# A change to a kernel

A Trainium2 kernel in raw Bass. Each change is traced through the code before it is run; then its result is given, and at the end why.

## The inputs

From the reference program:

~~~python
D_MODEL = 1024
BATCH = 1
SEQ = 256
DEPTH = 2
N_HEADS = 16
QK_NOPE_DIM = 64
QK_ROPE_DIM = 32
QK_DIM = QK_NOPE_DIM + QK_ROPE_DIM
V_HEAD_DIM = 64
Q_LORA_RANK = 384
KV_LORA_RANK = 256
ROPE_THETA = 10000.0
Q_BLOCK = 128
HYENA_WIDTH = 1024
HYENA_ORDER = 2
SHORT_CONV_WIDTH = 3
FILTER_EMB_DIM = 33
FILTER_HIDDEN = 64
DECAY_TARGET = 1e-2
FAST_DECAY_PCT = 0.3
SLOW_DECAY_PCT = 1.5
N_EXPERTS = 16
EC_CAPACITY_FACTOR = 2
EXPERT_FF = 1408
N_BRANCHES = 2
RMS_EPS = 1e-6
COL_Q = 0
COL_KV = COL_Q + Q_LORA_RANK
COL_KROPE = COL_KV + KV_LORA_RANK
COL_HYENA = COL_KROPE + QK_ROPE_DIM
COL_GATE = COL_HYENA + (HYENA_ORDER + 1) * HYENA_WIDTH
IN_COLS = COL_GATE + N_BRANCHES * D_MODEL
kernel_name = "hybrid_mla_hyena_ec_moe_encoder"
~~~

The reference program's inputs, by name, type and shape:

~~~text
x: float32 [1, 256, 1024]
norm1_w: float32 [2, 1024]
w_in: float32 [2, 1024, 5792]
q_a_norm_w: float32 [2, 384]
w_q_b: float32 [2, 384, 1536]
kv_a_norm_w: float32 [2, 256]
w_kv_b: float32 [2, 256, 2048]
q_norm_w: float32 [2, 96]
k_norm_w: float32 [2, 96]
short_conv_w: float32 [2, 3, 3072]
short_conv_b: float32 [2, 3072]
filt_w1: float32 [2, 33, 64]
filt_b1: float32 [2, 64]
filt_freq1: float32 [2, 64]
filt_w2: float32 [2, 64, 64]
filt_b2: float32 [2, 64]
filt_freq2: float32 [2, 64]
filt_w3: float32 [2, 64, 2048]
filt_skip: float32 [2, 2, 1024]
w_attn_branch: float32 [2, 1024, 1024]
w_hyena_branch: float32 [2, 1024, 1024]
w_out: float32 [2, 1024, 1024]
norm2_w: float32 [2, 1024]
router_w: float32 [2, 1024, 16]
expert_w_gate: float32 [2, 16, 1024, 1408]
expert_w_up: float32 [2, 16, 1024, 1408]
expert_w_down: float32 [2, 16, 1408, 1024]
~~~

## The kernel

This version passes the check below. Parts that the changes do not touch are left out, as marked.

~~~python
from contextlib import ExitStack
import concourse.bass as bass
from concourse import mybir
F32 = mybir.dt.float32
ALU = mybir.AluOpType
ACT = mybir.ActivationFunctionType
AX = mybir.AxisListType
ds = bass.ds
P = 128
D, S, DEPTH = 1024, 256, 2
SB, DB = S // P, D // P
NH, NOPE, ROPE, VD = 16, 64, 32, 64
QK = NOPE + ROPE
HALF = ROPE // 2
QR, KVR = 384, 256
LAT = QR + ROPE + KVR
QB, KVB = QR // P, KVR // P
E, FF = 16, 1408
CAP = 2 * S // E
GROUP = P // CAP
NG = E // GROUP
CT = P // CAP
FB = 3
FT = FB * P
NF_TILES = FF // P
TILES = [[FB * j + b for j in range(CT) if FB * j + b < NF_TILES] for b in range(FB)]
QW = [min(FT, FF - FT * j) for j in range(CT)]
ROWS_LAST = CAP * len(TILES[FB - 1])
NF = 384
HW = 512
EPS = 1e-6
FREE = 1
X_FREE = 3
UNIT = DB * 512
NU, RING, RING_UNITS = 17, 5, 14
SLOT_AT = (0, 4096, 9984, 14080, 18176)
SLOT = DB * FF
M1AT = 8192
M2AT = M1AT + DB * LAT
IA = 6
UP_TAIL = IA - (DB - IA)
A_COLS = IA * FF
GBU = 2 * SLOT - A_COLS
SPARE = NF_TILES * D + A_COLS - 12 * 1024 - DB * S - 3072 + 256
def unit_slot(n):
    return (n + 4) % RING
def uT_block(b):
    return b // 4 % 3 * DB + b // 12 * 4 + b % 4
UNITS_IN_SLOT = [sum(unit_slot(n) == s for n in range(RING_UNITS)) for s in range(RING)]
C_ID = 0
C_COS = P
C_SIN = C_COS + SB * HALF
C_IOTA = C_SIN + SB * HALF
C_ONES = C_IOTA + P
C_EPS = C_ONES + 1
C_SUM = C_EPS + 1
C_F = C_SUM + E
C_IF = C_F + SB * NF
C_FEAT = C_IF + 3 * S
C_N = C_FEAT + S
KSC = QR + KVR
TWO_PI = 6.283185307179586
TWO_PI_PARTS = (6.28125, 0.0019350051879882812, 3.0199159795074593e-07)
ROUND = 12582912.0
PI_BELOW = 3.1415925
V_N1, V_QA, V_KVA = 0, DB, DB + QB
V_CW = V_KVA + KVB
V_CB = V_CW + 3 * 24
V_SKIP = V_CB + 24
V_FB1 = V_SKIP + 16
V_N = V_FB1 + 4
W_N2, W_RT = 0, DB
EP = 32
W_N = DB + DB * EP
def build(nc, x, vecs, fvecs, qkw_in, consts_in, decay_in, w_lat, w_q_b, units_in,
          filt12, filt3, w_ga, w_gbu, w_down, out):
    with ExitStack() as ctx:
        def sb(name, cols):
            return ctx.enter_context(nc.sbuf_tensor(name, [P, cols], F32))
        def sem(name):
            return ctx.enter_context(nc.semaphore(name))
        ring = sb("ring", 2 * SLOT)
        region = sb("region", 12 * 1024 + SPARE + DB * S + 3072)
        R = region[:, 0:12 * 1024]
        aT_t = region[:, 12 * 1024 + SPARE:12 * 1024 + SPARE + DB * S]
        W = region[:, 12 * 1024 + SPARE + DB * S:12 * 1024 + SPARE + DB * S + 3072]
        xt = sb("x", SB * D)
# ... lines 88 to 93 left out
        small = sb("small", 344)
        ps_t = ctx.enter_context(nc.psum_tensor("ps", [P, 8, 512], F32))
        def bank(b, n=512, off=0, rows=P, row0=0):
            return ps_t[row0:row0 + rows, b, off:off + n]
        ident = cst[:, C_ID:C_ID + P]
        x3 = xt[:, :].rearrange("p (b d) -> p b d", b=SB)
        xnT = xnT_t[:, :].rearrange("p (i s) -> p i s", i=DB)
        xn2 = xnT_t[:, :].rearrange("p (b d) -> p b d", b=SB)
        uT = uT_t[:, :].rearrange("p (c s) -> p c s", s=S)
        aT = aT_t[:, :].rearrange("p (i s) -> p i s", s=S)
# ... lines 104 to 122 left out
        qkT = W[:, 2048:3072].rearrange("p (t c) -> p t c", t=2)
        decay = region[:, 12 * 1024:12 * 1024 + 2048].rearrange("p (b c) -> p b c", b=SB)
        hflt = W[:, 2048:3072].rearrange("p (b c) -> p b c", b=SB)
        yT_t = W[:, 0:1536].rearrange("p (b c) -> p b c", b=3)
# ... lines 127 to 142 left out
        lgT = uT_t[:, 4096:4096 + S]
        work = uT_t[0:E, 4352:4352 + S]
        rank = uT_t[0:E, 4608:4608 + S]
        picked = uT_t[0:E, 4864:4864 + S]
        ptok = uT_t[0:E, 5120:5120 + S]
        top8 = uT_t[0:E, 5376:5384]
        aff = uT_t[:, 5400:5400 + SB * E].rearrange("p (b e) -> p b e", b=SB)
        pos = uT_t[:, 5440:5440 + SB * E].rearrange("p (b e) -> p b e", b=SB)
        ones = cst[:, C_ONES:C_ONES + 1]
        n1 = small[:, 0:4]
        lr = small[:, 4:12]
        r2 = small[:, 340:344]
        ssqk = small[:, 12:76]
        rqk = small[:, 76:140]
        kr = small[:, 140:204].rearrange("p (b t c) -> p b t c", b=SB, t=2)
        krA = small[:, 204:268].rearrange("p (b t c) -> p b t c", b=SB, t=2)
        kss = small[:, 268:270]
        nmax = small[:, 270:274]
        rsum = small[:, 274:278]
        n2 = small[:, 278:282]
        lmax = small[:, 282:286]
        kt = small[:, 286:288]
        n2b = small[:, 336:338]
        hsum, hinv, hskip = small[:, 288:304], small[:, 304:320], small[:, 320:336]
        krB = uT_t[:, 2600:2664].rearrange("p (b t c) -> p b t c", b=SB, t=2)
        qsq_rows = uT_t[:, 3072:6144].rearrange("p (r c) -> p r c", c=QK)
        ksq_rows = aT_t[:, :].rearrange("p (r c) -> p r c", c=NOPE)
        pos_flat = uT_t[:, 5440:5440 + SB * E]
        sg_early = [ring[:, M1AT + i * 512:M1AT + (i + 1) * 512] for i in range(3)]
        sg_early.append(region[:, 12 * 1024 + 2048:12 * 1024 + 2560])
        m1 = ring[:, M1AT:M2AT].rearrange("p (i c) -> p i c", i=DB)
        m2 = ring[:, M2AT:M2AT + QB * NH * QK].rearrange("p (i c) -> p i c", i=QB)
        def unit(n):
            if n >= RING_UNITS:
                return R[:, (n - RING_UNITS) * UNIT:(n - RING_UNITS + 1) * UNIT]
            a = SLOT_AT[unit_slot(n)]
            return ring[:, a:a + UNIT]
        def unit8(n):
            return unit(n).rearrange("p (i c) -> p i c", i=DB)
        wkv = unit(0).rearrange("p (i c) -> p i c", i=KVB)
        wg_a = (ring[:, GBU:2 * SLOT], region[:, NF_TILES * D:NF_TILES * D + A_COLS])
        wg_b = ring[:, 0:SLOT - A_COLS]
        wg = [[a[:, i * FF:(i + 1) * FF] for i in range(IA)] + [wg_b[:, i * FF:(i + 1) * FF] for i in range(DB - IA)]
              for a in wg_a]
        wgbu = ring[:, 0:GBU]
        wu = [ring[:, SLOT - A_COLS + i * FF:SLOT - A_COLS + (i + 1) * FF] for i in range(DB)]
        wd = R[:, 0:NF_TILES * D].rearrange("p (r d) -> p r d", r=NF_TILES)
        names = """one_dve consts_in dft_in vec_in fvec_in qkw_in filt_in decay_in wqb_in wgbu_in wu_tail_in out_done
        norm1_rms r_dve r2_dve xT_psum xw_dve xw_act r_psum xnT_dve lat_psum lat_rms lat_ready latT_psum latT_dve latT_act
        filt_psum arg_dve sin_act q_psum q_act kv_psum kv_dve ksq_act qkss_dve qkrms_act qw_pool kw_pool rqk_dve qkr_pool qkw_scaled qk_ready
        proj_psum conv_act conv_dve
        qkT_psum qkT_act score_psum max_dve exp_act p_dve pT_psum pT_dve pv_psum oT_act
        f3_psum h_dve habs_act habs_pool dft_psum hsum_psum spec_dve swap_act
        zT_psum z_act zf_psum prod_dve shift_act yf_dve y_psum post_dve
        gate_psum branch_psum sig_act merged_dve
        wout_psum xmid_dve norm2_rms xn2_act xn2T_psum xn2T_dve xn2T_act lgT_psum lgT_dve lg_psum lmax_dve lexp_act
        aff_dve affT_psum pos_dve pos_psum
        pick_dve xs_psum xs_dve gsel_dve gselT_psum gselT_act gate_a gate_done up_done sil_act hid_dve hT_psum hT_dve
# ... lines 201 to 210 left out
        def _(sp):
            for L in range(DEPTH):
                def unit_is_used(n):
                    if n == 0:
                        sp.wait_ge(s["kv_psum"], (L + 1) * 8)
                    elif n < 7:
                        sp.wait_ge(s["proj_psum"], L * 24 + 4 * n)
                    elif n < 15 and (n - 7) % 4 < 2:
                        sp.wait_ge(s["gate_psum"], L * 8 + (4 if n < 11 else 8))
                    elif n < 15:
                        sp.wait_ge(s["branch_psum"], L * 8 + (4 if n < 11 else 8))
                    else:
                        sp.wait_ge(s["wout_psum"], L * 4 + 2 * (n - 14))
                if L == 0:
                    for t in range(SB):
                        sp.dma_start(x3[:, t], x[0, t * P:(t + 1) * P]).then_inc(x_in[t], 16)
                else:
                    sp.wait_ge(s["post_dve"], L * 4 + FREE)
                    sp.dma_start(vec[:, :], vecs[L]).then_inc(s["vec_in"], 16)
                sp.wait_ge(s["up_done"], L * E + FREE)
                for k in range(2):
                    cols = slice(DB * LAT // 2 * k, DB * LAT // 2 * (k + 1))
                    sp.dma_start(ring[:, M1AT + cols.start:M1AT + cols.stop], w_lat[L, :, cols]).then_inc(wlat_in[k], 16)
                sp.dma_start(unit(1), units_in[L, 1]).then_inc(unit_in[unit_slot(1)], 16)
                sp.dma_start(m2, w_q_b[L].rearrange("(i p) c -> p i c", p=P)).then_inc(s["wqb_in"], 16)
                sp.dma_start(unit(0), units_in[L, 0]).then_inc(unit_in[unit_slot(0)], 16)
                sp.dma_start(qkw[:, :], qkw_in[ds(L, 1), :].to_broadcast([P, 2 * QK])).then_inc(s["qkw_in"], 16)
                if L == 0:
                    sp.dma_start(cst[:, C_F:C_N], consts_in[:, C_F:C_N]).then_inc(s["dft_in"], 16)
                sp.wait_ge(s["xs_dve"], L * NG + FREE)
                sp.dma_start(fvec[:, :], fvecs[L]).then_inc(s["fvec_in"], 16)
                def load_gate_a(e):
                    sp.dma_start(wg_a[e % 2], w_ga[L * E + e]).then_inc(wga_in[e % 2], 16)
                def load_gate_b_up(e):
                    sp.dma_start(wgbu, w_gbu[L * E + e]).then_inc(s["wgbu_in"], 16)
                def load_gate_b_up_first(k):
                    cols = (slice(0, SLOT_AT[2]), slice(SLOT_AT[2], GBU))[k]
                    sp.dma_start(wgbu[:, cols], w_gbu[L * E, :, cols]).then_inc(s["wgbu_in"], 16)
                def load_gate_b_up_last(e):
                    for cols, arrived in ((slice(0, A_COLS), "wgbu_in"), (slice(A_COLS, 2 * SLOT - A_COLS), "wu_tail_in")):
                        sp.dma_start(wgbu[:, cols], w_gbu[L * E + e, :, cols]).then_inc(s[arrived], 16)
                def load_down(e):
                    sp.dma_start(R[:, 0:NF_TILES * D], w_down[L * E + e]).then_inc(wd_in[0], 16)
                def load_down_block(e, b, arrived):
                    cols = slice(CT * D * b, CT * D * b + len(TILES[b]) * D)
                    sp.dma_start(R[:, cols], w_down[L * E + e, :, cols]).then_inc(arrived, 16)
                for n in range(2, RING_UNITS):
                    if n == 3:
                        sp.wait_ge(s["q_psum"], (L + 1) * 6)
                    if n >= RING:
                        unit_is_used(n - RING)
                    sp.dma_start(unit(n), units_in[L, n]).then_inc(unit_in[unit_slot(n)], 16)
                for k, (reader, count) in enumerate((("prod_dve", 2), ("prod_dve", 4), ("yf_dve", 4))):
                    sp.wait_ge(s[reader], L * 4 + count)
                    sp.dma_start(unit(RING_UNITS + k), units_in[L, RING_UNITS + k]).then_inc(late_in[k], 16)
                unit_is_used(9)
                unit_is_used(10)
                load_gate_a(0)
                unit_is_used(11)
                unit_is_used(12)
                load_gate_b_up_first(0)
                unit_is_used(13)
                load_gate_b_up_first(1)
                for b in range(FB):
                    unit_is_used(RING_UNITS + b)
                    load_down_block(0, b, wd_in[0])
                sp.wait_ge(s["lgT_psum"], L + 1)
                sp.wait_ge(s["norm2_rms"], L + 1)
                load_gate_a(1)
                for e in range(1, E):
                    if e < E - 1:
                        sp.wait_ge(s["gate_a"], L * E + e)
                        load_gate_a(e + 1)
                    sp.wait_ge(s["up_done"], L * E + e + FREE)
                    (load_gate_b_up if e < E - 1 else load_gate_b_up_last)(e)
                    sp.wait_ge(s["o_psum"], L * E + e + FREE)
                    if e < E - 1:
                        load_down(e)
                    else:
                        for b in range(FB):
                            load_down_block(e, b, wd_in[b])
            sp.wait_ge(s["x_dve"], DEPTH * E * 4 + X_FREE)
# ... lines 293 to 323 left out
        def _(pe):
            mm = nc.tensor.matmul
            tp = nc.tensor.transpose
            def unit_arrived(L, n):
                if n >= RING_UNITS:
                    pe.wait_ge(late_in[n - RING_UNITS], 16 * (L + 1))
                else:
                    pe.wait_ge(unit_in[unit_slot(n)], 16 * (L * UNITS_IN_SLOT[unit_slot(n)] + n // RING + 1))
            for n in ("gate_done", "up_done", "o_psum"):
                pe.sem_inc(s[n], FREE)
            for L in range(DEPTH):
                pe.wait_ge(s["consts_in"], 16)
                for k in range(4):
# ... lines 337 to 341 left out
                    for i in range(4 * c, 4 * c + 4):
                        m = tp(bank(i // 2, P, i % 2 * S + t * P), x3[:, t, i * P:(i + 1) * P], ident)
                    if t == 1:
                        m.then_inc(s["xT_psum"], 1)
                def xw_arrived(i):
                    if i == 4:
                        pe.wait_ge(s["xw_dve"], L + 1)
                    else:
                        pe.wait_ge(s["xw_act"], 3 * L + (1, 2, None, 3)[i // 2])
                for t in range(SB):
                    for i in range(DB):
                        if t == 0 and i % 4 == 0:
                            pe.wait_ge(wlat_in[i // 4], 16 * (L + 1))
                        if t == 0 and i % 2 == 0:
                            xw_arrived(i)
                        mm(bank(4 + 2 * t, QR + ROPE), xw[:, i, t * P:(t + 1) * P], m1[:, i, 0:QR + ROPE],
                           start=i == 0, stop=i == DB - 1)
                    for i in range(DB):
                        m = mm(bank(5 + 2 * t, KVR), xw[:, i, t * P:(t + 1) * P], m1[:, i, QR + ROPE:LAT],
                               start=i == 0, stop=i == DB - 1)
                    if t == 0:
# ... lines 363 to 369 left out
                def next_block():
                    b = next(blocks)
                    n, j = 1 + b // 4, b % 4
                    if j == 0:
                        unit_arrived(L, n)
                    if b >= 2:
                        pe.wait_ge(s["conv_dve"], L * 24 + b - 1)
                    half_block(b, 0)
                    def rest():
                        half_block(b, 1).then_inc(s["proj_psum"], 1)
                    return rest
                def half_block(b, k):
                    n, j = 1 + b // 4, b % 4
                    for i in range(4 * k, 4 * k + 4):
                        m = mm(bank(b % 2, S), unit8(n)[:, i, j * P:(j + 1) * P], xnT[:, i],
                               start=i == 0, stop=i == DB - 1)
                    return m
# ... lines 387 to 397 left out
                mm(bank(7, S), w12[0:33, 0:P], cst[0:33, C_FEAT:C_FEAT + S],
                   start=True, stop=True).then_inc(s["filt_psum"], 1)
                pe.wait_ge(s["wqb_in"], 16 * (L + 1))
                pe.wait_ge(s["latT_dve"], 2 * (L + 1))
                pe.wait_ge(s["latT_act"], L + 1)
                for g in range(6):
# ... lines 404 to 410 left out
                    if g == 1:
                        pe.wait_ge(s["consts_in"], 16)
                        pe.wait_ge(s["sin_act"], 2 * L + 1)
                        mm(bank(7, S), w12[:, 64:64 + P], h1T, start=True, stop=True).then_inc(s["filt_psum"], 1)
                unit_arrived(L, 0)
                for g in range(8):
# ... lines 417 to 427 left out
                def next_gates():
                    i, g = next(gates)
                    if i == 0:
                        n = 7 + g
                        unit_arrived(L, n)
                    elif i >= 2 and g == 0:
                        pe.wait_ge(s["sig_act"], L * 8 + i)
                    gate_product(i, g, bank(7 if i else 2, S, g * S))
                def gate_product(i, g, dst):
                    for k in range(DB):
                        m = mm(dst, unit8(7 + 4 * (i // 4) + g)[:, k, i % 4 * P:(i % 4 + 1) * P], xnT[:, k],
                               start=k == 0, stop=k == DB - 1)
                    if g == 1:
                        m.then_inc(s["gate_psum"], 1)
# ... lines 442 to 500 left out
                def z_transposed(it):
                    n, c = it // 2, it % 2
                    if it >= 2:
                        pe.wait_ge(s["post_dve"], L * 4 + it - 1 + FREE)
                    if it >= 1:
                        pe.wait_ge(s["z_act"], L * 4 + it)
                    for t in range(SB):
                        for j in range(4):
                            m = tp(bank(t, P, j * P), uT[:, 4 * c + j, t * P:(t + 1) * P], ident)
                    m.then_inc(s["zT_psum"], 1)
# ... lines 511 to 532 left out
                def to_spectrum(it):
# ... lines 534 to 541 left out
                    for f in range(3):
                        if it == 0 and f == 2:
                            pe.wait_ge(s["spec_dve"], (L + 1) * 16)
                        for t in range(SB):
                            m = mm(bank(2 + f), cst[:, C_F + t * NF + f * P:C_F + t * NF + (f + 1) * P],
                                   z_t[:, c, t], start=t == 0, stop=t == SB - 1)
                        m.then_inc(s["zf_psum"], 1)
                def from_spectrum(it):
                    pe.wait_ge(s["yf_dve"], L * 4 + it + 1)
                    if it >= 1:
                        pe.wait_ge(s["post_dve"], L * 4 + it + FREE)
                    for j in range(4):
                        for f in range(3):
                            m = mm(bank(5 + j // 2, S, (j % 2) * S), yT_t[:, f, j * P:(j + 1) * P],
                                   cst[:, C_IF + f * S:C_IF + (f + 1) * S], start=f == 0, stop=f == 2)
                        if j % 2:
                            m.then_inc(s["y_psum"], 1)
# ... lines 559 to 565 left out
                for i in range(DB):
                    c, j = i // 4, i % 4
                    for g in range(0 if i >= 4 else 2, 4):
# ... lines 569 to 573 left out
                        if g == 2 and i >= 2:
                            pe.wait_ge(s["merged_dve"], L * 8 + i - 1)
                        if g == 3 and i == 0:
                            pe.wait_ge(s["post_dve"], (L + 1) * 4 + FREE)
# ... lines 578 to 581 left out
                        for k in range(DB):
                            m = mm(dst, unit8(n)[:, k, j * P:(j + 1) * P], (aT if g == 2 else uT)[:, k],
                                   start=k == 0, stop=k == DB - 1)
                    m.then_inc(s["branch_psum"], 1)
                def x_transposed(c):
                    for t in range(SB):
                        pe.wait_ge(s["xmid_dve"], L * 4 + 2 * c + t + 1)
                        for b in (2 * c, 2 * c + 1):
                            for i in (2 * b, 2 * b + 1):
                                m = tp(bank(b, P, i % 2 * S + t * P), x3[:, t, i * P:(i + 1) * P], ident)
                            if t == 1:
                                m.then_inc(s["xn2T_psum"], 1)
                pe.wait_ge(s["merged_dve"], L * 8 + 7)
                for c in range(2):
                    n = 15 + c
                    unit_arrived(L, n)
                    for t in range(SB):
                        if c and t:
                            x_transposed(0)
                        for k in range(DB):
                            if c == 0 and t == 0 and k == DB - 1:
                                pe.wait_ge(s["merged_dve"], (L + 1) * 8)
                            m = mm(bank(4 + 2 * c + t), mT[:, k, t * P:(t + 1) * P], unit8(n)[:, k],
                                   start=k == 0, stop=k == DB - 1)
                        m.then_inc(s["wout_psum"], 1)
                x_transposed(1)
                pe.wait_ge(s["fvec_in"], 16 * (L + 1))
                for i in range(DB):
                    if i % 4 == 0:
                        pe.wait_ge(s["xn2T_dve"], 2 * L + 1 + i // 4)
                        pe.wait_ge(s["xn2T_act"], 2 * L + 1 + i // 4)
                    m = mm(bank(4, S, rows=EP, row0=EP * (i % 4)), fvec[:, W_RT + i * EP:W_RT + (i + 1) * EP], aT[:, i],
                           start=i < 4, stop=i >= 4)
                m.then_inc(s["lgT_psum"], 1)
                pe.wait_ge(s["consts_in"], 16)
                pe.wait_ge(s["lgT_dve"], L + 1)
                for t in range(SB):
                    m = mm(bank(5, E, t * E), lgT[:, t * P:(t + 1) * P], cst[:, C_SUM:C_SUM + E], start=True, stop=True)
                m.then_inc(s["lg_psum"], 1)
                pe.wait_ge(s["aff_dve"], L + 1)
                for t in range(SB):
                    m = tp(bank(6, P, t * P, rows=E), aff[:, t], ident)
                m.then_inc(s["affT_psum"], 1)
                pe.wait_ge(s["consts_in"], 16)
                pe.wait_ge(s["pos_dve"], L + 1)
                for t in range(SB):
                    m = tp(bank(7, E, t * E), ptok[:, t * P:(t + 1) * P], ident[0:E, 0:E])
                m.then_inc(s["pos_psum"], 1)
                def group(g, last):
                    pe.wait_ge(s["pick_dve"], L * NG + g + 1)
                    pe.wait_ge(s["xn2_act"], L + 1)
                    pe.wait_ge(s["o_act"], L * E + g * GROUP + FREE)
                    pe.wait_ge(s["o_dve"], L * E + g * GROUP + FREE)
                    for i in range(DB):
                        for t in range(SB):
                            m = mm(bank(i // 4, P, (i % 4) * P), xn2[:, t, i * P:(i + 1) * P], pick[:, t],
                                   start=t == 0, stop=t == SB - 1)
                        if i % 4 == 3:
                            m.then_inc(s["xs_psum"], 1)
                    pe.wait_ge(s["xs_dve"], L * NG + g + 1 + FREE)
                    for q in range(GROUP):
                        e = g * GROUP + q
                        n = L * E + e
                        def product(b, w, i):
                            for j in range(CT):
                                m = mm(bank(b, QW[j], rows=CAP, row0=CAP * j), xs[:, i, q * CAP:(q + 1) * CAP],
                                       w[i][:, j * FT:j * FT + QW[j]], start=i == 0, stop=i == DB - 1)
                            return m
                        pe.wait_ge(wga_in[q % 2], 8 * L * E + 32 * g + 16 * (q // 2) + 16)
                        pe.wait_ge(s["sil_act"], n + FREE)
                        for i in range(IA):
                            m = product(2, wg[q % 2], i)
                        m.then_inc(s["gate_a"], 1)
                        pe.wait_ge(s["wgbu_in"], 16 * (L * (E + 1) + 2 + e))
                        for i in range(IA, DB):
                            m = product(2, wg[q % 2], i)
                        m.then_inc(s["gate_done"], 1)
                        pe.wait_ge(s["hid_dve"], n + FREE)
                        for i in range(DB):
                            if last and q == GROUP - 1 and i == UP_TAIL:
                                pe.wait_ge(s["wu_tail_in"], 16 * (L + 1))
                            m = product(3, wu, i)
                        m.then_inc(s["up_done"], 1)
                        pe.wait_ge(s["gsel_dve"], n + 1)
                        for t in range(SB):
                            m = tp(bank(4, P, t * P), gsel[:, t], ident)
                        m.then_inc(s["gselT_psum"], 1)
                        pe.wait_ge(s["hid_dve"], n + 1 + FREE)
                        for b in range(FB):
                            r = CAP * len(TILES[b])
                            m = tp(bank(5, r, b * P), hid_e[0:r, b * P:(b + 1) * P], ident[0:r, 0:r])
                        m.then_inc(s["hT_psum"], 1)
                        pe.wait_ge(s["hT_dve"], n + 1)
                        pe.wait_ge(s["o_act"], n + FREE)
                        pe.wait_ge(s["o_dve"], n + FREE)
                        for b in range(FB):
# ... lines 678 to 681 left out
                            for c in range(2):
                                for j in range(len(TILES[b])):
                                    m = mm(bank(c, rows=CAP, row0=CAP * j),
                                           hT[:, b * P + CAP * j:b * P + CAP * (j + 1)],
                                           wd[:, CT * b + j, c * 512:(c + 1) * 512], start=b == 0,
                                           stop=j >= len(TILES[b + 1]) if b < FB - 1 else True)
                        m.then_inc(s["o_psum"], 1)
                        pe.wait_ge(s["gselT_act"], n + 1)
                        for k in range(4):
# ... lines 691 to 693 left out
                            if k == 1:
                                pe.wait_ge(s["o_dve"], n + 1 + FREE)
                            pe.wait_ge(s["x_dve"], n * 4 + max(k - 1, 0) + X_FREE)
                            mm(bank(6 + k % 2), gselT[:, t * P:(t + 1) * P], o_sb[:, c * 512:(c + 1) * 512],
                               start=True, stop=True).then_inc(s["y2_psum"], 1)
                with pe.Fori(0, NG - 1) as g:
                    group(g, False)
                group(NG - 1, True)
        @block.scalar
        def _(act):
            af = nc.scalar.activation
            def conv(L, b):
                ch = uT_block(b)
                act.wait_ge(s["proj_psum"], L * 24 + b + 1)
                af(uT[:, ch], bank(b % 2, S), ACT.Identity, bias=vec[:, V_CB + ch:V_CB + ch + 1],
                   scale=vec[:, V_CW + 24 + ch:V_CW + 25 + ch]).then_inc(s["conv_act"], 1)
            def load_sqrt_table():
                af(small[:, 339:340], small[:, 338:339], ACT.Sqrt)
# ... lines 712 to 717 left out
            for L in range(DEPTH):
                load_sqrt_table()
                def squares_of_x(t):
                    if L == 0:
                        act.wait_ge(x_in[t], 16)
                    else:
                        act.wait_ge(s["x_dve"], L * E * 4 + X_FREE - 2 + 2 * t)
                    af(W[:, t * D:(t + 1) * D], x3[:, t], ACT.Square, accum_out=n1[:, t:t + 1])
# ... lines 726 to 776 left out
                for h in range(NH + 1):
                    if h < NH:
                        act.wait_ge(s["qkT_psum"], L * NH + h + 1)
                        af(qkT[0:QK, h % 2], bank(2, rows=QK), ACT.Copy).then_inc(s["qkT_act"], 1)
                        act.wait_ge(s["max_dve"], L * NH + h + 1)
                        for t in range(SB):
# ... lines 783 to 791 left out
                def sigmoids(i, dst, b):
                    act.wait_ge(s["gate_psum"], L * 8 + i + 1)
                    af(dst, bank(b), ACT.Sigmoid).then_inc(s["sig_act"], 1)
                sigmoids(0, sg_early[0], 2)
                def abs_h(it):
                    act.wait_ge(s["h_dve"], L * 4 + it + 1)
                    if it >= 1:
                        act.wait_ge(s["hsum_psum"], L * 4 + it)
                    af(habs, W[:, 2048:3072], ACT.Abs).then_inc(s["habs_act"], 1)
                abs_h(0)
                for it in range(4):
# ... lines 803 to 805 left out
                    act.wait_ge(s["spec_dve"], L * 16 + 4 * it + 1)
                    cs = slice(c * HW, (c + 1) * HW)
                    af(spec[0:64, n, 3, cs], spec[64:128, n, 2, cs], ACT.Copy)
                    af(spec[64:128, n, 3, cs], spec[0:64, n, 2, cs], ACT.Copy).then_inc(s["swap_act"], 1)
                def z_out(it):
                    act.wait_ge(s["zT_psum"], L * 4 + it + 1)
                    for t in range(SB):
                        m = af(z_t[:, it % 2, t], bank(t), ACT.Copy)
                    m.then_inc(s["z_act"], 1)
                z_out(0)
                z_out(1)
                for it in range(4):
# ... lines 818 to 820 left out
                    af(prod2[0:64, 2], prod2[64:128, 0], ACT.Copy)
                    af(prod2[64:128, 2], prod2[0:64, 1], ACT.Copy).then_inc(s["shift_act"], 1)
                    if it >= 1:
                        sigmoids(it, sg_early[it], 7)
                for i in range(4, DB):
                    if i >= 6:
                        act.wait_ge(s["merged_dve"], L * 8 + i - 1)
                    sigmoids(i, sg[:, i % 2], 2 * (i % 2))
                def squares(c):
                    act.wait_ge(s["xmid_dve"], L * 4 + 2 * c + 2)
                    for t in range(SB):
                        af(W[:, t * HW:(t + 1) * HW], x3[:, t, c * HW:(c + 1) * HW], ACT.Square,
                           accum_out=(n2, n2b)[c][:, t:t + 1])
                    act.drain()
                def scaled_copies(b):
                    act.wait_ge(s["xn2T_psum"], L * 4 + b + 1)
                    for i in (2 * b, 2 * b + 1):
                        m = af(aT[:, i], bank(b, S, (i % 2) * S), ACT.Copy, scale=fvec[:, W_N2 + i:W_N2 + i + 1])
                    m.then_inc(s["xn2T_act"], 1)
                load_sqrt_table()
                squares(0)
                act.wait_ge(s["fvec_in"], 16 * (L + 1))
                af(n2[:, 2:4], n2[:, 0:2], ACT.Identity, bias=eps, scale=1.0 / D)
                scaled_copies(1)
                squares(1)
                scaled_copies(3)
                for t in range(SB):
                    m = af(n2[:, 2 + t:3 + t], n2b[:, t:t + 1], ACT.Sqrt, bias=n2[:, 2 + t:3 + t], scale=1.0 / D)
                m.then_inc(s["norm2_rms"], 1)
                act.wait_ge(s["lmax_dve"], L + 1)
                for t in range(SB):
                    m = af(aff[:, t], bank(5, E, t * E), ACT.Exp, bias=lmax[:, t:t + 1],
                           scale=n2[:, t:t + 1], accum_out=lmax[:, 2 + t:3 + t])
                m.then_inc(s["lexp_act"], 1)
                for t in range(SB):
                    m = af(xn2[:, t], x3[:, t], ACT.Copy, scale=n2[:, t:t + 1])
                m.then_inc(s["xn2_act"], 1)
                with act.Fori(0, E) as e:
                    n = L * E + e
                    act.wait_ge(s["gate_done"], n + 1 + FREE)
                    act.wait_ge(s["hid_dve"], n + FREE)
                    af(sil[:, 0:2 * P], bank(2, 2 * P), ACT.Silu)
                    af(sil[0:ROWS_LAST, 2 * P:FT], bank(2, P, 2 * P, rows=ROWS_LAST),
                       ACT.Silu).then_inc(s["sil_act"], 1)
                    act.wait_ge(s["gselT_psum"], n + 1)
                    af(gselT, bank(4, S), ACT.Copy).then_inc(s["gselT_act"], 1)
                    act.wait_ge(s["o_psum"], n + 1 + FREE)
                    af(o_sb[:, 0:512], bank(0), ACT.Copy).then_inc(s["o_act"], 1)
        @block.vector
        def _(dve):
            tt, ts, stt = nc.vector.tensor_tensor, nc.vector.tensor_scalar, nc.vector.scalar_tensor_tensor
            recip, copy, reduce = nc.vector.reciprocal, nc.vector.tensor_copy, nc.vector.tensor_reduce
            def conv(L, b):
                ch = uT_block(b)
                dve.wait_ge(s["conv_act"], L * 24 + b + 1)
                pb = b % 2
                stt(uT[:, ch, 1:S], bank(pb, S - 1), vec[:, V_CW + ch:V_CW + ch + 1], uT[:, ch, 1:S],
                    ALU.mult, ALU.add)
                dve.drain()
                stt(uT[:, ch, 0:S - 1], bank(pb, S - 1, 1), vec[:, V_CW + 48 + ch:V_CW + 49 + ch],
                    uT[:, ch, 0:S - 1], ALU.mult, ALU.add).then_inc(s["conv_dve"], 1)
            def sine_argument(L, k):
                dve.wait_ge(s["filt_psum"], 2 * L + k + 1)
                a, turns, rest = (rr[:, i * S:(i + 1) * S] for i in range(3))
                c = V_FB1 + 2 * k
                ts(a, bank(7, S, rows=64), vec[0:64, c:c + 1], vec[0:64, c + 1:c + 2], ALU.add, ALU.mult)
                dve.drain()
                ts(turns, a, 1.0 / TWO_PI, ROUND, ALU.mult, ALU.add)
# ... lines 889 to 892 left out
                for part in TWO_PI_PARTS:
                    stt(rest, turns, -part, src, ALU.mult, ALU.add)
                    dve.drain()
                    src = rest
                ts(rest, rest, PI_BELOW, -PI_BELOW, ALU.min, ALU.max).then_inc(s["arg_dve"], 1)
            def rope(T, A, B, cos, sin, swap=None):
                tt(A, T, cos, ALU.mult)
                tt(B[:, :, 0], T[:, :, 1], sin, ALU.mult)
                tt(B[:, :, 1], T[:, :, 0], sin, ALU.mult)
                dve.drain()
                tt(T[:, :, 0], A[:, :, 0], B[:, :, 0], ALU.subtract)
                tt(T[:, :, 1], A[:, :, 1], B[:, :, 1], ALU.add)
            nc.vector.memset(small[:, 338:339], 1.0).then_inc(s["one_dve"], 1)
            for n in ("post_dve", "xs_dve", "hid_dve", "o_dve"):
                dve.sem_inc(s[n], FREE)
            dve.sem_inc(s["x_dve"], X_FREE)
            for L in range(DEPTH):
# ... lines 910 to 984 left out
                for t in range(SB):
# ... lines 986 to 1001 left out
                    dve.drain()
                nc.vector.tensor_copy(kt, kss).then_inc(s["qk_ready"], 1)
                conv(L, 6)
                conv(L, 7)
                blocks = iter(range(8, 24))
                for h in range(NH + 1):
# ... lines 1008 to 1018 left out
                    if h < NH:
                        dve.wait_ge(s["score_psum"], L * NH + h + 1)
                        reduce(nmax[:, 2 * (h % 2):2 * (h % 2) + 2],
                               bank(3 + h % 2).rearrange("p (t k) -> p t k", t=SB), AX.X, ALU.max,
                               negate=True).then_inc(s["max_dve"], 1)
                    if h >= 1:
                        dve.wait_ge(s["pT_psum"], L * NH + g + 1)
                        copy(W[:, 1024 + 512 * (g % 2):1536 + 512 * (g % 2)], bank(5 + g % 2)).then_inc(s["pT_dve"], 1)
                    if h < NH - 1:
                        conv(L, next(blocks))
                def decayed(it):
                    if it == 0:
                        dve.wait_ge(s["decay_in"], 16 * (L + 1))
                    else:
                        dve.wait_ge(s["dft_psum"], L * 12 + 3 * it)
                        dve.wait_ge(s["habs_act"], L * 4 + it)
                    dve.wait_ge(s["f3_psum"], L * 4 + it + 1)
                    c = it % 2
                    for t in range(SB):
                        m = tt(hflt[:, t], bank(2 * (it % 2) + t), decay[:, t, c * HW:(c + 1) * HW], ALU.mult)
                    m.then_inc(s["h_dve"], 1)
                decayed(0)
                for it in range(4):
                    n, c = it // 2, it % 2
                    cs = slice(c * HW, (c + 1) * HW)
                    for k, f in enumerate((2, 0, 1)):
                        if k == 2 and it < 3:
                            decayed(it + 1)
                        dve.wait_ge(s["dft_psum"], L * 12 + 3 * it + k + 1)
                        copy(spec[:, n, f, cs], bank(5 + f)).then_inc(s["spec_dve"], 1)
                    dve.wait_ge(s["hsum_psum"], L * 4 + it + 1)
                    k = n * DB + 4 * c
                    copy(hsum[:, k:k + 4], bank(4, 4)).then_inc(s["spec_dve"], 1)
                    dve.drain()
                    recip(hinv[:, k:k + 4], hsum[:, k:k + 4])
                    tt(hskip[:, k:k + 4], hsum[:, k:k + 4], vec[:, V_SKIP + k:V_SKIP + k + 4], ALU.mult)
                    dve.drain()
                def products(it):
                    n, c = it // 2, it % 2
                    cs = slice(c * HW, (c + 1) * HW)
                    dve.drain()
                    dve.wait_ge(s["zf_psum"], L * 12 + 3 * it + 1)
# ... lines 1061 to 1070 left out
                def spectrum(it):
                    dve.drain()
                    if it >= 1:
                        dve.wait_ge(s["y_psum"], L * 8 + 2 * it)
                    tt(yT_t[:, 0], prod[:, 0], prod[:, 1], ALU.subtract)
                    tt(yT_t[:, 1], prod[:, 2], prod[:, 3], ALU.add)
                    dve.wait_ge(s["shift_act"], L * 4 + it + 1)
                    tt(yT_t[0:64, 2], prod2[0:64, 0], prod2[0:64, 2], ALU.subtract)
                    tt(yT_t[64:128, 2], prod2[64:128, 1], prod2[64:128, 2], ALU.add).then_inc(s["yf_dve"], 1)
# ... lines 1080 to 1102 left out
                for i in range(DB):
                    dve.wait_ge(s["sig_act"], L * 8 + i + 1)
                    dve.wait_ge(s["branch_psum"], L * 8 + i + 1)
                    gm = gm_t[:, i % 2]
                    tt(gm, sg[:, i % 2] if i >= 4 else sg_early[i], bank(2 * (i % 2) + 1), ALU.mult)
                    dve.drain()
                    tt(mT[:, i], gm[:, 0:S], gm[:, S:2 * S], ALU.add).then_inc(s["merged_dve"], 1)
                for k in range(4):
                    c, t = k // 2, k % 2
                    dve.wait_ge(s["wout_psum"], L * 4 + k + 1)
                    xc = x3[:, t, c * 512:(c + 1) * 512]
                    tt(xc, xc, bank(4 + k), ALU.add).then_inc(s["xmid_dve"], 1)
                dve.wait_ge(s["fvec_in"], 16 * (L + 1))
                for b in (0, 2):
                    dve.wait_ge(s["xn2T_psum"], L * 4 + b + 1)
                    for i in (2 * b, 2 * b + 1):
                        m = ts(aT[:, i], bank(b, S, (i % 2) * S), fvec[:, W_N2 + i:W_N2 + i + 1], None, ALU.mult)
                    m.then_inc(s["xn2T_dve"], 1)
                dve.wait_ge(s["norm2_rms"], L + 1)
                recip(n2[:, 0:2], n2[:, 2:4])
                dve.wait_ge(s["lgT_psum"], L + 1)
                copy(lgT, bank(4, S)).then_inc(s["lgT_dve"], 1)
                dve.wait_ge(s["lg_psum"], L + 1)
                reduce(lmax[:, 0:2], bank(5, SB * E).rearrange("p (t e) -> p t e", t=SB), AX.X, ALU.max,
                       negate=True)
                dve.drain()
                tt(lmax[:, 0:2], lmax[:, 0:2], n2[:, 0:2], ALU.mult).then_inc(s["lmax_dve"], 1)
                dve.wait_ge(s["lexp_act"], L + 1)
                recip(lmax[:, 2:4], lmax[:, 2:4])
                dve.drain()
                for t in range(SB):
                    m = ts(aff[:, t], aff[:, t], lmax[:, 2 + t:3 + t], None, ALU.mult)
                m.then_inc(s["aff_dve"], 1)
                dve.wait_ge(s["affT_psum"], L + 1)
                copy(work, bank(6, S, rows=E))
                dve.drain()
                for _ in range(CAP // 8):
                    nc.vector.max(top8, work)
                    dve.drain()
                    nc.vector.match_replace(work, top8, work, -1.0)
                    dve.drain()
                ts(picked, work, 0.0, None, ALU.is_lt)
                dve.drain()
                nc.vector.tensor_tensor_scan(rank, picked, picked, 0.0, ALU.add, ALU.max)
                dve.drain()
                tt(ptok, rank, picked, ALU.mult).then_inc(s["pos_dve"], 1)
                dve.wait_ge(s["pos_psum"], L + 1)
                copy(pos_flat, bank(7, SB * E))
                dve.drain()
                with dve.Fori(0, NG) as g:
                    for t in range(SB):
                        m = tt(pick[:, t].rearrange("p (q c) -> p q c", q=GROUP),
                               cst[:, C_IOTA:C_IOTA + P].rearrange("p (q c) -> p q c", q=GROUP),
                               pos[:, t, ds(g * GROUP, GROUP)].unsqueeze(2).to_broadcast([P, GROUP, CAP]),
                               ALU.is_equal)
                    m.then_inc(s["pick_dve"], 1)
                    for b in range(2):
                        dve.wait_ge(s["xs_psum"], 2 * (L * NG + g) + b + 1)
                        m = tt(xs[:, 4 * b:4 * b + 4], bank(b).rearrange("p (i c) -> p i c", i=4),
                               fvec[:, W_N2 + 4 * b:W_N2 + 4 * b + 4].unsqueeze(2).to_broadcast([P, 4, P]),
                               ALU.mult)
                    m.then_inc(s["xs_dve"], 1)
                    for q in range(GROUP):
                        e = g * GROUP + q
                        n = L * E + e
                        for t in range(SB):
# ... lines 1169 to 1174 left out
                        tt(hid_e[0:ROWS_LAST, 2 * P:FT], sil[0:ROWS_LAST, 2 * P:FT],
                           bank(3, P, 2 * P, rows=ROWS_LAST), ALU.mult).then_inc(s["hid_dve"], 1)
                        dve.wait_ge(s["hT_psum"], n + 1)
                        copy(hT[:, 0:2 * P + ROWS_LAST], bank(5, 2 * P + ROWS_LAST)).then_inc(s["hT_dve"], 1)
                        dve.wait_ge(s["o_psum"], n + 1 + FREE)
                        copy(o_sb[:, 512:1024], bank(1)).then_inc(s["o_dve"], 1)
                        for k in range(4):
                            t, c = k // 2, k % 2
# ... lines 1183 to 1219 left out
def kernel(**inputs):
    import concourse.bacc as bacc
    import numpy as np
    from concourse.bass_utils import run_bass_kernel_spmd
    a = {k: np.asarray(v) for k, v in inputs.items()}
    def cols(v):
        return v.reshape(DEPTH, -1, P).transpose(0, 2, 1)
    def k_major(w):
        return w.reshape(DEPTH, -1, P, w.shape[-1]).transpose(0, 2, 1, 3)
    def k_major_experts(w, tiles):
        w = w.reshape(DEPTH * E, -1, P, w.shape[-1])[:, tiles]
        return w.transpose(0, 2, 1, 3).reshape(DEPTH * E, P, -1)
    small = np.zeros((DEPTH, P, 4), np.float32)
    for i, name in enumerate(("filt_b1", "filt_freq1", "filt_b2", "filt_freq2")):
        small[:, 0:64, i] = a[name]
    vecs = np.concatenate([cols(a["norm1_w"]), cols(a["q_a_norm_w"]), cols(a["kv_a_norm_w"]),
                           cols(a["short_conv_w"].reshape(DEPTH, -1)), cols(a["short_conv_b"]),
                           cols(a["filt_skip"].reshape(DEPTH, -1)), small], 2)
    router = np.pad(k_major(a["router_w"]), ((0, 0), (0, 0), (0, 0), (0, EP - E)))
    fvecs = np.concatenate([cols(a["norm2_w"]), router.reshape(DEPTH, P, -1)], 2)
    qkw = np.concatenate([a["q_norm_w"], a["k_norm_w"]], 1)
    w_in = k_major(a["w_in"])
    kv0, rope0, hy0 = QR, QR + KVR, QR + KVR + ROPE
    gate0 = hy0 + 3 * D
    w_lat = np.concatenate([w_in[..., 0:QR], w_in[..., rope0:hy0], w_in[..., kv0:rope0]], 3).reshape(DEPTH, P, -1)
    w_kv = k_major(a["w_kv_b"]).reshape(DEPTH, P, KVB, NH, 2, NOPE).transpose(0, 1, 2, 4, 3, 5)
    units = [w_kv.reshape(DEPTH, P, UNIT)]
    def half(w, c0):
        return w[..., c0:c0 + HW].reshape(DEPTH, P, UNIT)
    w_a, w_h, w_o = k_major(a["w_attn_branch"]), k_major(a["w_hyena_branch"]), k_major(a["w_out"])
    for c in range(2):
        units += [half(w_in, hy0 + p * D + c * HW) for p in range(3)]
    for c in range(2):
        units += [half(w_in, gate0 + c * HW), half(w_in, gate0 + D + c * HW), half(w_a, c * HW), half(w_h, c * HW)]
    units += [half(w_o, 0), half(w_o, HW)]
    filt12 = np.zeros((DEPTH, 64, 192), np.float32)
    filt12[:, 0:33, 0:64] = a["filt_w1"]
    filt12[:, :, 64:128] = a["filt_w2"]
    consts, decay = constants()
    w_gate, w_up = (k_major_experts(a[w], range(DB)) for w in ("expert_w_gate", "expert_w_up"))
    feed = {
        "x_in": a["x"], "vecs": vecs, "fvecs": fvecs, "qkw": qkw, "consts": consts, "decay": decay,
        "w_lat": w_lat, "w_q_b": a["w_q_b"], "units": np.stack(units, 1), "filt12": filt12,
        "filt3": a["filt_w3"],
        "w_ga": w_gate[:, :, 0:A_COLS], "w_gbu": np.concatenate([w_gate[:, :, A_COLS:], w_up], 2),
        "w_down": k_major_experts(a["expert_w_down"], [r for tiles in TILES for r in tiles]),
    }
    nc = bacc.Bacc("TRN2", target_bir_lowering=False, num_devices=1, dynamic_dma_scratch_size=2048)
    arrays, args = {}, []
    for name, v in feed.items():
        v = np.ascontiguousarray(v)
        arrays[name + "_dram"] = v
        args.append(nc.dram_tensor(name + "_dram", v.shape, mybir.dt.from_np(v.dtype), kind="ExternalInput").ap())
    args.append(nc.dram_tensor("out_dram", (1, S, D), F32, kind="ExternalOutput").ap())
    build(nc, *args)
    r = run_bass_kernel_spmd(nc, [arrays], core_ids=[0])
    return r.results[0]["out_dram"]
~~~

## The check

Each version is built for the chip and then run in the instruction-level simulator with its race detector on. The run must end, and the outputs must be finite and agree with the reference within bounds. A version can fail by a data race, a semaphore race, a deadlock, NaN or inf, wrong values, a read of memory that it has not written, or a refusal by the build. The simulator fills memory that was never written with NaN and refuses most reads of bytes that still belong to an earlier tile.

## Change 1, to the kernel above

~~~diff
--- before.py
+++ after.py
@@ -28,20 +28,22 @@
 ROWS_LAST = CAP * len(TILES[FB - 1])
 NF = 384
 HW = 512
+WARM = 6
 EPS = 1e-6
 FREE = 1
 X_FREE = 3
 UNIT = DB * 512
 NU, RING, RING_UNITS = 17, 5, 14
-SLOT_AT = (0, 4096, 9984, 14080, 18176)
+SLOT_AT = (0, 4096, 8576, 14336, 18432)
 SLOT = DB * FF
 M1AT = 8192
 M2AT = M1AT + DB * LAT
-IA = 6
-UP_TAIL = IA - (DB - IA)
+IA = 7
+UP_TAIL = 5
 A_COLS = IA * FF
 GBU = 2 * SLOT - A_COLS
-SPARE = NF_TILES * D + A_COLS - 12 * 1024 - DB * S - 3072 + 256
+UP_TAIL_AT = SLOT - A_COLS + UP_TAIL * FF
+SPARE = NF_TILES * D + A_COLS - 12 * 1024 - DB * S - 3072
 def unit_slot(n):
     return (n + 4) % RING
 def uT_block(b):
@@ -168,8 +170,8 @@
         qsq_rows = uT_t[:, 3072:6144].rearrange("p (r c) -> p r c", c=QK)
         ksq_rows = aT_t[:, :].rearrange("p (r c) -> p r c", c=NOPE)
         pos_flat = uT_t[:, 5440:5440 + SB * E]
-        sg_early = [ring[:, M1AT + i * 512:M1AT + (i + 1) * 512] for i in range(3)]
-        sg_early.append(region[:, 12 * 1024 + 2048:12 * 1024 + 2560])
+        sg_early = [region[:, 12 * 1024 + 2048 + i * 512:12 * 1024 + 2560 + i * 512] for i in range(3)]
+        sg_early.append(ring[:, GBU:GBU + 512])
         m1 = ring[:, M1AT:M2AT].rearrange("p (i c) -> p i c", i=DB)
         m2 = ring[:, M2AT:M2AT + QB * NH * QK].rearrange("p (i c) -> p i c", i=QB)
         def unit(n):
@@ -247,7 +249,7 @@
                     cols = (slice(0, SLOT_AT[2]), slice(SLOT_AT[2], GBU))[k]
                     sp.dma_start(wgbu[:, cols], w_gbu[L * E, :, cols]).then_inc(s["wgbu_in"], 16)
                 def load_gate_b_up_last(e):
-                    for cols, arrived in ((slice(0, A_COLS), "wgbu_in"), (slice(A_COLS, 2 * SLOT - A_COLS), "wu_tail_in")):
+                    for cols, arrived in ((slice(0, UP_TAIL_AT), "wgbu_in"), (slice(UP_TAIL_AT, GBU), "wu_tail_in")):
                         sp.dma_start(wgbu[:, cols], w_gbu[L * E + e, :, cols]).then_inc(s[arrived], 16)
                 def load_down(e):
                     sp.dma_start(R[:, 0:NF_TILES * D], w_down[L * E + e]).then_inc(wd_in[0], 16)
@@ -265,6 +267,7 @@
                     sp.dma_start(unit(RING_UNITS + k), units_in[L, RING_UNITS + k]).then_inc(late_in[k], 16)
                 unit_is_used(9)
                 unit_is_used(10)
+                sp.wait_ge(s["merged_dve"], L * 8 + 4)
                 load_gate_a(0)
                 unit_is_used(11)
                 unit_is_used(12)
@@ -623,6 +626,9 @@
                     m = tp(bank(6, P, t * P, rows=E), aff[:, t], ident)
                 m.then_inc(s["affT_psum"], 1)
                 pe.wait_ge(s["consts_in"], 16)
+                pe.wait_ge(s["xn2_act"], L + 1)
+                for _ in range(WARM):
+                    mm(bank(0, S), ident, xn2[:, 0, 0:S], start=True, stop=True)
                 pe.wait_ge(s["pos_dve"], L + 1)
                 for t in range(SB):
                     m = tp(bank(7, E, t * E), ptok[:, t * P:(t + 1) * P], ident[0:E, 0:E])
@@ -842,8 +848,8 @@
                 act.wait_ge(s["fvec_in"], 16 * (L + 1))
                 af(n2[:, 2:4], n2[:, 0:2], ACT.Identity, bias=eps, scale=1.0 / D)
                 scaled_copies(1)
+                scaled_copies(3)
                 squares(1)
-                scaled_copies(3)
                 for t in range(SB):
                     m = af(n2[:, 2 + t:3 + t], n2b[:, t:t + 1], ACT.Sqrt, bias=n2[:, 2 + t:3 + t], scale=1.0 / D)
                 m.then_inc(s["norm2_rms"], 1)
@@ -1134,13 +1140,13 @@
                     m = ts(aff[:, t], aff[:, t], lmax[:, 2 + t:3 + t], None, ALU.mult)
                 m.then_inc(s["aff_dve"], 1)
                 dve.wait_ge(s["affT_psum"], L + 1)
-                copy(work, bank(6, S, rows=E))
-                dve.drain()
+                left = bank(6, S, rows=E)
                 for _ in range(CAP // 8):
-                    nc.vector.max(top8, work)
+                    nc.vector.max(top8, left)
                     dve.drain()
-                    nc.vector.match_replace(work, top8, work, -1.0)
+                    nc.vector.match_replace(work, top8, left, -1.0)
                     dve.drain()
+                    left = work
                 ts(picked, work, 0.0, None, ALU.is_lt)
                 dve.drain()
                 nc.vector.tensor_tensor_scan(rank, picked, picked, 0.0, ALU.add, ALU.max)
@@ -1264,7 +1270,7 @@
         "w_ga": w_gate[:, :, 0:A_COLS], "w_gbu": np.concatenate([w_gate[:, :, A_COLS:], w_up], 2),
         "w_down": k_major_experts(a["expert_w_down"], [r for tiles in TILES for r in tiles]),
     }
-    nc = bacc.Bacc("TRN2", target_bir_lowering=False, num_devices=1, dynamic_dma_scratch_size=2048)
+    nc = bacc.Bacc("TRN2", target_bir_lowering=False, num_devices=1, dynamic_dma_scratch_size=1024)
     arrays, args = {}, []
     for name, v in feed.items():
         v = np.ascontiguousarray(v)
~~~

### Trace

1. The hunks, in order.
- Constants: WARM = 6; SLOT_AT entries 2 to 4 move; IA 6 to 7; UP_TAIL 4 to 5; UP_TAIL_AT is new; SPARE drops its +256.
- `sg_early`: entries 0 to 2 move to region, entry 3 to `ring[:, GBU:GBU + 512]`.
- `load_gate_b_up_last` splits at UP_TAIL_AT.
- SP waits for merged_dve at L*8 + 4 before `load_gate_a(0)`.
- PE waits for xn2_act and runs six products into bank 0.
- ACT runs `scaled_copies(3)` before `squares(1)`.
- DVE reads bank 6 directly in the first top-8 trip instead of copying it.
- DMA scratch goes from 2048 to 1024.

2. Ring arithmetic. SLOT = 11264, A_COLS = 9856 and GBU = 22528 - 9856 = 12672. `wg_a[0]` is ring 12672..22528, `wg_b` is 0..1408, and `wu` runs from 1408 in eight tiles to 12672. The five unit slots are 0..4096, 4096..8192, 8576..12672, 14336..18432 and 18432..22528. None overlap and the last ends at the tensor's end.

3. Do the moved slots hit m1 or m2 too early? m1 is 8192..13568 and m2 is 13568..18176. Unit 0 is in slot 4 from 18432, unit 1 in slot 0 and unit 2 in slot 1, so none touches either one. Unit 3 (8576) overlaps m1 and unit 4 (14336) overlaps m2. SP issues `sp.wait_ge(s["q_psum"], (L + 1) * 6)` before unit 3, and the q products come after the latent products on PE, whose matmuls complete in order. Both overlaps are ordered.

4. Region. SPARE = 11264 + 9856 - 12288 - 2048 - 3072 = 3712, giving 21120 columns in all. `wg_a[1]` is 11264..21120, which ends exactly at the edge. aT_t starts at 16000 and W at 18048. Decay is 12288..14336, and the three early sigmoids are 14336..15872, below aT_t. The old +256 made SPARE 2560, which is decay plus one 512-column sigmoid, so nothing printed depends on a tail beyond the gate weights. Some view definitions are left out.

5. Are `sg_early[0..2]` overwritten before DVE reads them? The next writer is `load_gate_a(1)`. It waits for lgT_psum, whose matmuls follow xn2T_dve, which DVE increments after all its merges. It also waits for norm2_rms, which covers ACT's squares in W. The sigmoid write itself waits for gate_psum, while SP's layer start waited for the earlier experts' up_done. Those accesses are closed.

6. `sg_early[3]` is ring 12672..13184, between slot 2's end and slot 3's start. Its ACT write follows gate_psum, long after m1 was read. `load_gate_a(0)` writes the same bytes. Is waiting for units 9 and 10 enough? Not alone: branch_psum says only that PE finished. The added merged_dve wait, L*8 + 4, is met after the i = 3 merge, whose multiply reads `sg_early[3]` and is drained before the counting add. At L = 0 that value is 4, at L = 1 it is 12.

7. Could this wait deadlock? Merges 0 to 3 need units 7 to 10 and sigmoids 0 to 3. All RING_UNITS and the late units were issued by SP before this point. Nothing behind the wait is needed for the first four merges, so it resolves.

8. First gate/up load: columns 0..8576 follow units 11 and 12, columns 8576..12672 follow unit 13. The first piece covers slots 0 and 1 plus the now empty gap 8192..8576; the second is exactly slot 2. Two increments give 32, matching `16 * (L * (E + 1) + 2 + e)` at e = 0; a middle expert adds 16.

9. Last expert: UP_TAIL_AT = 1408 + 5*1408 = 8448. PE reads `wg_b` (0..1408) and up tiles 0 to 4 (to 8448) after wgbu_in, and waits for wu_tail_in at i = 5, whose tile starts at 8448. The split and the wait agree. The host's w_gbu has 1408 + 11264 = 12672 columns.

10. Gate products: IA = 7 uses seven tiles from A and i = 7 from B. `start=i == 0` and `stop=i == DB - 1` still open and close one group. For e = 2, SP waits gate_a for expert 0 before refilling the even buffer; gate_a now follows i = 6, the last read of that buffer.

11. Warm products. ident is a 128 by 128 stationary operand, and `xn2[:, 0, 0:S]` has 256 moving columns, output 256 fp32 in one bank: legal. ACT writes all of xn2 before xn2_act. ACT needs lg_psum through lmax_dve to get there, and PE issued that earlier; affT_psum was issued too, so DVE is not held. No cycle appears.

12. Does bank 0 still have a reader? DVE's b = 0 scaled copy read it, and PE had waited for xn2T_dve before lgT. ACT then reads bank 5 and DVE bank 6. `group` rewrites bank 0 later with start at t = 0, clearing the accumulation bits, and DVE waits for xs_psum from those later products. No stale sum leaks through.

13. ACT reorder. `scaled_copies(3)` waits for xn2T_psum L*4 + 4, which PE reaches through xmid_dve alone; `squares(1)` is not required. xn2T_act still counts block 1 and then block 3. `squares` ends in `act.drain()`, so n2b is landed before Sqrt, and n2[:, 2:4] was written before that drain. lgT_psum may now precede norm2_rms, but DVE and SP wait for both.

14. Direct PSUM read. `max` takes one PSUM input. `match_replace` takes top8 from SBUF and left from PSUM; the Trainium skill, under PSUM, limits VectorE to one PSUM tensor input, which this respects, and allows the match-replace pair more. `work` is written whole on trip 1, with 16 rows of 256, before trips 2 to 4 read it. Drains separate dependent steps. PE next touches bank 6 in the y2 products, after pick_dve, so no bank collision arises.

15. Space. Region grows by 1152*4 = 4608 bytes. Printed sizes are ring 90112, region 84480, x 8192 and small 1376. If the six left-out lines are vec 516, fvec 1056, qkw 768, constants 8520, xnT_t 8192 and uT_t 24576, the sum is 227788. Adding 1024 of scratch gives 228812, against 229376 active bytes per the Trainium skill's SBUF page. That leaves 564 bytes, enough for modest padding; the six sizes are inferred. Whether any GpSimd-queue DMA needs more than the smaller scratch is on lines left out.

16. Weighing: no printed access is unordered and the counts agree. The riskiest new access is gate A's load over `sg_early[3]`, closed by `sp.wait_ge(s["merged_dve"], L * 8 + 4)`. The remaining risk is a build refusal over the tight space or scratch. The forecast is that the version should pass.

Verdict before the run: it passes the check (chance of passing: 85 in 100).

### Result

The version passed the check. It also gave the right result on a Trainium2 chip.

## Why change 1 passed

A near version was refused by the build:

~~~text
AssertionError: ran out of SBUF while allocating tensor small (dt.float32[128, 344]); need 1376B, have 704B (base=228640, top=229344)
  line 1280, in kernel: build(nc, *args)
  line 96, in build: small = sb("small", 344)
  line 81, in sb: return ctx.enter_context(nc.sbuf_tensor(name, [P, cols], F32))
~~~

From that version to this one:

~~~diff
--- before.py
+++ after.py
@@ -1271,5 +1271,5 @@
         "w_down": k_major_experts(a["expert_w_down"], [r for tiles in TILES for r in tiles]),
     }
-    nc = bacc.Bacc("TRN2", target_bir_lowering=False, num_devices=1, dynamic_dma_scratch_size=2048)
+    nc = bacc.Bacc("TRN2", target_bir_lowering=False, num_devices=1, dynamic_dma_scratch_size=1024)
     arrays, args = {}, []
     for name, v in feed.items():
~~~

The place closest to breaking is SBUF space. The SPARE and IA edits grow `region` by 1152 columns, 4608 bytes per partition. `small`, the allocation named in the message, then has to fit in what remains. The line that keeps it right is `dynamic_dma_scratch_size=1024`.

The near version differs only in keeping 2048 there. Its message gives base=228640 and top=229344, so 704 bytes are free, while `sb("small", 344)` needs 344 * 4 = 1376. That is 672 short. Halving the scratch gives back 1024: 704 + 1024 = 1728, which holds 1376 with 352 to spare, provided the scratch counts one for one against that space. The pass is consistent with this.

The deciding rule, that everything must fit below the builder's top, comes from the message. The Trainium skill's SBUF page gives 224 KiB active, 229376 bytes; the builder's top is 32 lower.

A new overlap, `load_gate_a(0)` over `sg_early[3]`, is held by `sp.wait_ge(s["merged_dve"], L * 8 + 4)`; a version without that wait was not run.

The trace in hindsight. The forecast was right. Step 15 decided it, by adding up the space and counting the smaller scratch. One figure there is false: "That leaves 564 bytes". The message gives 704 free with the larger scratch, so 704 + 1024 - 1376 = 352 remain; its limit is 229344, not 229376. Six sizes in that sum were inferred from left-out lines; with 2048 of scratch and without `small` they give 228460, 180 below the message's base. Step 13's "may now precede norm2_rms" is false as a novelty: the old order also issued `scaled_copies(3)` before the Sqrt. The pass settles the doubts over space and over the smaller scratch. Step 6 soundly closes the overlap on `sg_early[3]`.

To carry over. When a change enlarges an SBUF buffer in a nearly full kernel, add up every allocation and the DMA scratch in bytes against the builder's own top, leaving room for padding. When it also moves a temporary into a load's target, check that the load waits for the temporary's last reader.
